# A change to a kernel

A Trainium2 kernel in raw Bass. Each change is traced through the code before it is run; then its result is given, and at the end why.

## The inputs

From the reference program:

~~~python
D_MODEL = 1024
BATCH = 1
SEQ = 256
DEPTH = 1
CHUNK = 64
Q_BLOCK = 128
HEAD_DIM = 64
D_MIX = D_MODEL
SB_HEADS = 8
SB_WIDTH = SB_HEADS * HEAD_DIM
RW_WIDTH = D_MIX - SB_WIDTH
RW_HEADS = RW_WIDTH // HEAD_DIM
DECAY_LORA = 64
AAA_LORA = 64
GATE_LORA = 128
RW_PROJ = 3 * RW_WIDTH + DECAY_LORA + AAA_LORA + GATE_LORA
PROJ_WIDTH = 3 * SB_WIDTH + RW_PROJ
D_FF = 2816
FFN_HALF = 0.5
RMS_EPS = 1e-6
LNX_EPS = 64e-5
GRID_W = 64
CTX_LEN = 256
EPS = 1e-6
N_HEADS = 8
HEAD_DIM_2 = D_MODEL // 16
QK_W = N_HEADS * 2 * HEAD_DIM_2
V_W = N_HEADS * 2 * HEAD_DIM_2
ATTN_SCALE = HEAD_DIM_2 ** -0.5
ROT_FREQS = HEAD_DIM_2 // 4
ROPE_BASE = 10000.0
LAMBDA_STD = 0.1
F_GROUPS = 4
F_GROUP_DIM = D_MODEL // 8
F_W = F_GROUPS * F_GROUP_DIM
Q_OFF = 0
K_OFF = Q_OFF + QK_W
V_OFF = K_OFF + QK_W
F_OFF = V_OFF + V_W
GA_OFF = F_OFF + F_W
GF_OFF = GA_OFF + D_MODEL
PROJ_W = GF_OFF + D_MODEL
N_GROUPS = 4
EXPERTS_PER_GROUP = 4
N_EXPERTS = N_GROUPS * EXPERTS_PER_GROUP
def setup_inputs(seed=0):
    out = dict(first_inputs(seed))
    for name, value in second_inputs(seed + 1).items():
        if name != "x":
            out[name + "_2"] = value
    return out
def setup_inputs(seed=0):
    import zlib
    import numpy as np
    out = dict(_drawn_inputs(seed))
    spreads = {}
    factors = {'sb_q_norm': 3.624,
     'sb_k_norm': 3.914,
     'rw_w2': 5.597,
     'rw_a0': 3.681,
     'rw_k_k': 4.615,
     'rw_k_a': 3.308,
     'rw_ln_w': 3.91,
     'rw_ln_b': 8.0,
     'norm_ffn2': 3.319,
     'b_mod_2': 3.524,
     'norm1_g_2': 8.0,
     'norm2_g_2': 6.545,
     'lam_q1_2': 64.0,
     'lam_k1_2': 64.0,
     'lam_q2_2': 5.192,
     'lam_k2_2': 4.702,
     'subln_g_2': 8.0,
     'b_router_group_2': 8.0,
     'b_router_expert_2': 8.0,
     'final_g_2': 8.106}
    for name, (base, spread) in spreads.items():
        noise = np.random.default_rng([zlib.crc32(name.encode()), seed]).standard_normal(out[name].shape)
        drawn = base * np.exp(spread * noise) if base else spread * noise
        out[name] = __import__('jax').numpy.asarray(drawn.astype(out[name].dtype))
    for name, factor in factors.items():
        out[name] = (out[name] * factor).astype(out[name].dtype)
    return out
~~~

## The kernel

This version passes the check below. Parts that the changes do not touch are left out, as marked.

~~~python
from contextlib import ExitStack
import numpy as np
import concourse.bass as bass
from concourse import mybir
P = 128
F32 = mybir.dt.float32
F32R = mybir.dt.float32r
U32 = mybir.dt.uint32
ACT = mybir.ActivationFunctionType
ALU = mybir.AluOpType
AX_X = mybir.AxisListType.X
T = 256
TT = T // P
D = 1024
KT = D // P
D_FF = 2816
FFC = D_FF // 256
# ... lines 18 to 109 left out
def build(nc, a, out):
    ctx = ExitStack()
    with ctx:
        shared = {
            "act_mix": [("tanh_w", 1), ("sig_g", 1), ("sig_w", 4), ("sig_a", 4), ("decays", 3), ("w_end", 1),
# ... lines 115 to 121 stand in the diff
                       ("gram_b", 4), ("gram_k", 4)],
            "pe_rms": [("sbo_ms", 2), ("y_mean", 2), ("y_var", 2)],
            "pe_tail": [("dft_1", 4), ("dft_2", 2), ("heads_ss", 4), ("logits", 1), ("places", 1), ("moe_sum", 1),
                        ("final_gain", 1)],
                        "dve_mix": [("cum", 2), ("kk_raw", 4), ("bonus_prod", 1), ("kk_unit", 1), ("b_bar", 1), ("k_bar", 1),
# ... lines 127 to 133 stand in the diff
                                  ("root", 2, ("n1", "n2", "n3", "ctx", "n4", "n5", "n6")),
                                  ("scaled", 2, ("n1", "n2", "n3", "ctx", "n4", "n5")),
                                  ("turned", 4, ("n1", "n2", "n3", "ctx", "n4", "n5")),
                                  ("cols_a", 4, ("n2", "ctx", "n4", "n5")),
                                  ("cols_v", 4, ("n2", "ctx", "n4", "n5")),
                                  ("hi", 8, ("n1", "n3")), ("lo", 8, ("n1", "n3")),
# ... lines 140 to 146 left out
        for group, events in shared.items():
            count = 0
            for name, n in events:
                base[name] = (group, count)
                count += n
        def S(name):
            group = base.get(name, (name, 0))[0]
            if group not in sems:
                sems[group] = ctx.enter_context(nc.semaphore(group))
            return sems[group]
        def W(name, n):
            before = base.get(name, (name, 0))[1]
            return S(name), n + before if before else n
        def sb(name, shape):
            return ctx.enter_context(nc.sbuf_tensor(name, shape, F32))
# ... lines 162 to 169 left out
        hall, hall_r = with_r("hall", [P, 2, KT, T])
        gb = sb("gb", [P, 2, D])
        arena, arena_r = with_r("arena", [P, 27 * 1024])
        modc = sb("modc", [P, 48])
        small = sb("small", [P, 72])
        ps = ctx.enter_context(nc.psum_tensor("ps", [P, 8, 512], F32))
# ... lines 176 to 181 left out
        def A(blk, n=1024, off=0):
            return arena[:, blk * 1024 + off:blk * 1024 + off + n]
        def AR(blk, n=1024, off=0):
            return arena_r[:, blk * 1024 + off:blk * 1024 + off + n]
# ... lines 186 to 188 left out
        def slot(n):
            return ring[:, (n % RING) * SLOT:(n % RING + 1) * SLOT]
        def cols(n):
            return slot(n).rearrange("p (k n) -> p k n", k=KT)
# ... lines 193 to 199 stand in the diff
        def n_split(n):
            return n if n < N_WIN else n - (N_FFN2 - N_WIN)
        def hi_cols(n):
            return hi(n).rearrange("p (k n) -> p k n", k=KT)
        def lo_cols(n):
            return lo(n).rearrange("p (k n) -> p k n", k=KT)
        def hi_rows(n):
            return hi(n).rearrange("p (k n) -> p k n", k=2)
        def lo_rows(n):
            return lo(n).rearrange("p (k n) -> p k n", k=2)
# ... lines 210 to 212 left out
        norm_after = {"n2": ("x1_done", 4), "n3": ("x2_done", 4), "n4": ("x3_done", 4), "n5": ("x4_done", 4)}
        N_FFN1 = 0
        N_WIN = N_FFN1 + 3 * FFC
        N_WOUT = N_WIN + 13
        N_FFN2 = N_WOUT + 4
        N_WIN2 = N_FFN2 + 3 * FFC
        N_GATES = N_WIN2 + 14
        N_FO = N_WIN2 + 22
        N_AO = N_FO + 2
        N_O2 = N_AO + 4
        N_EXP = N_O2 + 4
# ... lines 224 to 235 left out
        wmod, wmod_2 = ([A(j, 2048).rearrange("p (k n) -> p k n", k=KT) for j in js] for js in ((0, 2), (4, 6)))
        mod_acc, mod_acc_2, ctx_acc = A(4, 4096), A(8, 2048), A(10, 2048)
        mod_prod = [A(2, 2048).rearrange("p (k n) -> p k n", k=KT)] * 2
        sg = A(19).rearrange("p (b n) -> p b n", b=2)
        hid, hid_lo, hid_hi = (m.rearrange("p (b f n) -> p b f n", b=2, f=2) for m in (A(20), AR(20), AR(12)))
# ... lines 241 to 261 left out
        mix = [tiles(26), tiles(2)]
# ... lines 263 to 274 left out
        both_hi, both_lo = AR(23, 4096).rearrange("p (c k n) -> p c k n", c=2, k=KT), hall_r
# ... lines 276 to 278 left out
        f_t, four_t = tiles(14), tiles(14)
        ga, gf = (A(j, 2048).rearrange("p (k n) -> p k n", k=8) for j in (15, 17))
        rope_raw, rope_sh = ([A(j + g, 512).rearrange("p (f n) -> p f n", f=2) for g in range(2)] for j in (19, 21))
        probs = [A(19 + j).rearrange("p (i n) -> p i n", i=2) for j in range(4)]
        att = [A(23 + j).rearrange("p (t n) -> p t n", t=TT) for j in range(2)]
        att_t = [tiles(j) for j in range(2)]
        heads = A(25, 2048).rearrange("p (h n) -> p h n", h=8)
# ... lines 286 to 291 stand in the diff
        w_route, row_f = A(9, 160).rearrange("p (k n) -> p k n", k=KT), A(10, 1044)[0:1, :]
        h_sel = A(0).rearrange("p (k n) -> p k n", k=KT)
        hs, hs_t = A(1, 512), A(1, 512, 512).rearrange("p (k n) -> p k n", k=4)
        y_e = A(2)
        pick, pick_g = (A(3, 256, j).rearrange("p (t n) -> p t n", t=TT) for j in (0, 256))
        pick_t = A(3, 256, 512).rearrange("p (t n) -> p t n", t=TT)
        pos_tab, gate_tab = A(4, 132), A(4, 132, 132)
        n_rounds = A(4, 1, 264)
# ... lines 300 to 302 left out
        def banks(b0):
            return ps[:, b0:b0 + 2, :].rearrange("p b (f n) -> p (b f) n", f=2)
# ... lines 305 to 313 left out
        def _(sp):
            def load(n, src, it=None, per=0):
                if n >= RING:
                    sp.wait_ge(*W("w_used", at(n - RING + 1, it, per)))
                view = slot(n).rearrange("p (k n) -> p k n", k=src.shape[1])
# ... lines 319 to 323 left out
            def ffn(n0, tag):
                def chunk(i, it=None):
                    load(n0 + n_gate(i), c256(tag + "_gate", at(i, it, 2)), it, 6)
                    load(n0 + n_up(i), c256(tag + "_up", at(i, it, 2)), it, 6)
                    if i >= 1:
                        load(n0 + n_down(i - 1), r256(tag + "_down", at(i - 1, it, 2)), it, 6)
# ... lines 330 to 336 left out
                load(n0 + n_down(FFC - 1), r256(tag + "_down", FFC - 1))
# ... lines 338 to 342 left out
            for c in range(4):
                load(N_WOUT + c, r256("w_out", c))
            ffn(N_FFN2, "ffn2")
            W2_ORDER = (4, 5, 6, 7, 0, 1, 2, 3) + tuple(range(8, 22))
            for j, c in enumerate(W2_ORDER):
                load(N_WIN2 + j, c256("w_in_2", c))
            for c in range(2):
                load(N_FO + c, w_four[:, :, c * 512:(c + 1) * 512])
            for c in range(4):
                load(N_AO + c, c256("w_attn_out_2", c))
            for c in range(4):
                load(N_O2 + c, r256("w_out_2", c))
# ... lines 355 to 373 left out
        def _(pool):
# ... lines 375 to 404 left out
            pool.wait_ge(*W("w_used", N_FFN1 + 3 * FFC))
# ... lines 406 to 425 left out
            pool.wait_ge(*W("w_used", N_FFN2))
            modulate("2", wmod_2, 4, 0, [(mod_prod, ctx_acc), (wmod_2, mod_acc_2)])
            pool.wait_ge(*W("x4_done", 4))
# ... lines 429 to 432 left out
        def _(pe):
            def weight(n, it=None, per=0):
                pe.wait_ge(*W(f"w_in_slot{n % RING}", at(16 * (n // RING + 1), it, 16 * per // RING)))
            def split_weight(n, it=None, per=0):
                pe.wait_ge(*W("w_lo", at(n_split(n) + 1, it, per)))
            def mm(out_, lhsT, rhs, start=True, stop=True, group=False):
                return pe.matmul(out_, lhsT, rhs, start=start, stop=stop, skip_group_check=group)
            def norm_transposes(tag, b0=0, src=None):
                for t in range(TT):
                    pe.wait_ge(*W(tag + "_scaled", t + 1))
                    for k in range(KT):
                        m = pe.transpose(ps[:, b0 + k // 2, (k % 2) * T + t * P:(k % 2) * T + (t + 1) * P],
                                         (xn if src is None else src)[:, t, k * P:(k + 1) * P], ident)
                        if t == TT - 1 and k % 2:
                            m.then_inc(S(tag + "_turned"), 1)
# ... lines 448 to 450 left out
            def mm3(out_, w, h, start=True, stop=True, group=False):
                for i, j in ((0, 0), (1, 0), (0, 1)):
                    m = pe.matmul(out_, w[i], h[j], start=start and i + j == 0, stop=stop and j == 1,
                                  skip_group_check=group)
                return m
            def ffn(n0, tag):
                def half(n, bank, it, first=False):
                    split_weight(n, it, 6)
                    for f in range(2):
                        for k in range(KT):
                            if first and f == 0:
                                pe.wait_ge(*W(tag_of_norm[tag] + "_lo", k + 1))
                            m = mm3(ps[:, bank, f * T:(f + 1) * T],
                                    [w[:, k, f * P:(f + 1) * P] for w in (hi_cols(n), lo_cols(n))],
                                    [h_hi[:, k, :], h_lo[:, k, :]], start=k == 0, stop=k == KT - 1)
                    m.then_inc(S("w_used"), 1)
                def down(i, it=None):
                    n = n0 + n_down(i)
                    split_weight(n, it, 6)
                    pe.wait_ge(*W(tag + "_hidden", at(i + 1, it, 2)))
                    for f in range(2):
                        for t in range(TT):
                            for h in range(2):
                                m = mm3(ps[:, 4 + 2 * t + h, :],
                                        [z[:, i % 2, f, t * P:(t + 1) * P] for z in (hid_hi, hid_lo)],
                                        [w[:, f, h * 512:(h + 1) * 512] for w in (hi_rows(n), lo_rows(n))],
                                        start=i == 0 and f == 0, stop=i == FFC - 1 and f == 1, group=True)
                    m.then_inc(S("w_used"), 1)
                def chunk(i, it=None):
                    if i >= 2:
                        pe.wait_ge(*W(tag + "_silu", at(i - 1, it, 2)))
                    half(n0 + n_gate(i), 2 * (i % 2), it, i == 0)
                    if i >= 2:
                        pe.wait_ge(*W(tag + "_hidden", at(i - 1, it, 2)))
                    half(n0 + n_up(i), 2 * (i % 2) + 1, it)
# ... lines 486 to 494 left out
                if n0 == N_FFN2:
                    pe.wait_ge(*W("mod_kept_2", 16))
                    pe.wait_ge(*W("f2_hidden", FFC))
# ... lines 498 to 504 stand in the diff
                        for t in range(TT):
                            for h in range(2):
                                m = mm(ps[:, 4 + 2 * t + h, :], lhs(2 * c + f)[:, t * P:(t + 1) * P],
                                       rows(n0 + c)[:, f, h * 512:(h + 1) * 512],
                                       start=c == 0 and f == 0, stop=c == 3 and f == 1, group=True)
                    m.then_inc(S("w_used"), 1)
# ... lines 511 to 515 left out
            norm_transposes("n1", 4)
# ... lines 517 to 533 left out
            norm_transposes("n2")
            normed("n2")
            h_t = hall[:, 1]
            def project(j, token_major=False):
                n = N_WIN + j
                weight(n)
                if j >= 4:
                    pe.wait_ge(*W("win_copied", j - 3))
                for f in range(2):
                    for k in range(KT):
                        if token_major:
                            m = mm(ps[:, j % 4, f * 256:(f + 1) * 256], h_t[:, k, f * P:(f + 1) * P],
                                   cols(n)[:, k, :], start=k == 0, stop=k == KT - 1)
                        else:
                            m = mm(ps[:, j % 4, f * T:(f + 1) * T], cols(n)[:, k, f * P:(f + 1) * P], h_t[:, k, :],
                                   start=k == 0, stop=k == KT - 1)
                m.then_inc(S("w_used"), 1)
            lora_w, lora_a, lora_g = small_w["w2"], small_w["a2"], small_w["g2"]
            def four(b0, f, sem):
                for k in range(4):
                    m = f(ps[:, b0 + k // 2, (k % 2) * T:(k % 2 + 1) * T], k)
                    if k % 2:
                        m.then_inc(S(sem), 1)
# ... lines 557 to 579 left out
            def by_token(src, b0, sem):
                for t in range(TT):
                    for k in range(4):
                        m = pe.transpose(ps[:, b0 + t, k * P:(k + 1) * P], src[:, k, t * P:(t + 1) * P], ident)
                    m.then_inc(S(sem), 1)
# ... lines 585 to 603 left out
            def gram(src, t, b0, sem):
                for h in range(8):
# ... lines 606 to 609 left out
                    if h % 4 == 3:
                        m.then_inc(S(sem), 1)
# ... lines 612 to 661 left out
            def inv(level, t, what):
                for h in range(8):
# ... lines 664 to 666 left out
                    for q in range(2):
                        half = slice(q * CH, (q + 1) * CH)
# ... lines 669 to 690 left out
            for c in range(NCH):
                t, base = c // 2, (c % 2) * CH
                rows_ = slice(base, base + CH)
# ... lines 694 to 726 left out
            pe.wait_ge(*W("y_kept", 4))
            four(4, lambda o, k: mm(o, head_mean, y_rw[:, k, :]), "y_mean")
            pe.wait_ge(*W("y_sq", 2))
# ... lines 730 to 736 stand in the diff
            pe.wait_ge(*W("mod_cols", 3))
            pe.wait_ge(*W("f2_hidden", FFC))
            norm_transposes("ctx", 0, ctx_x)
            def product(j, group, part=slice(0, 2)):
                n = N_WIN2 + j
                split_weight(n)
                if j >= 2:
                    pe.wait_ge(*W("w2_copied", j - 1))
                b0 = 2 * (j % 2)
                if group == "v":
                    for t in range(4):
                        for k in range(KT):
                            m = mm3(ps[:, b0 + t // 2, (t % 2) * 256:(t % 2 + 1) * 256],
                                    [z[:, t // 2, k, (t % 2) * P:(t % 2 + 1) * P] for z in (both_hi, both_lo)],
                                    [hi_cols(n)[:, k, :], lo_cols(n)[:, k, :]], start=k == 0, stop=k == KT - 1)
                else:
                    for f in range(2):
                        for k in range(KT):
                            if group == "k":
                                o = ps[:, b0 + f, part.start * T:part.stop * T]
                                h = [z[:, part, k, :] for z in (both_hi, both_lo)]
                            else:
                                o = ps[:, b0, f * T:(f + 1) * T]
                                h = [z[:, 1, k, :] for z in (both_hi, both_lo)]
                            m = mm3(o, [w[:, k, f * P:(f + 1) * P] for w in (hi_cols(n), lo_cols(n))], h,
                                    start=k == 0, stop=k == KT - 1)
                if part.stop == 2:
                    m.then_inc(S("w_used"), 1)
            pe.wait_ge(*W("ctx_lo", 1))
            for j in range(2):
                product(j, "k", slice(0, 1))
            norm_transposes("n4", 4)
            pe.wait_ge(*W("n4_lo", 1))
            for j in range(2):
                product(j, "k", slice(1, 2))
# ... lines 772 to 784 left out
            pe.wait_ge(*W("lam_prod", 1))
            mm(ps[:, 1, 0:2], ones, small[:, 34:36]).then_inc(S("lam_sum"), 1)
            def weights_by_key(h):
                for t in range(TT):
# ... lines 789 to 793 left out
                    m.then_inc(S("att_turned"), 1)
# ... lines 795 to 818 left out
            pe.wait_ge(*W("dft_mid", 4))
            dft_n = C("dft_n").rearrange("p (t c n) -> p t c n", t=TT, c=2)
            for g in range(4):
                for t in range(TT):
                    for c in range(2):
                        m = mm(ps[:, 2 + g // 2, (g % 2) * T:(g % 2 + 1) * T], dft_mid[:, t, g, c * P:(c + 1) * P],
                               dft_n[:, t, c, :], start=t == 0 and c == 0, stop=t == 1 and c == 1)
                if g % 2:
                    m.then_inc(S("dft_2"), 1)
            pe.wait_ge(*W("heads_sq", 2))
            for h in range(8):
# ... lines 830 to 855 stand in the diff
            for t in range(TT):
                for k in range(KT):
                    mm(ps[:, 0, 32 * t:32 * t + 20], hall[:, 1, k, t * P:(t + 1) * P], w_route[:, k, :],
                       start=k == 0, stop=False)
                m = mm(ps[:, 0, 32 * t:32 * t + 20], ones[0:1, :], row_f[:, 1024:1044], start=False)
# ... lines 861 to 870 left out
            pe.wait_ge(*W("x4_done", 4))
            for b in range(4):
                m = mm(ps[:, 4 + b, :], zero_blk, cst[:, 0:512], stop=False, group=True)
            m.then_inc(S("gathered"), 1)
            def scatter(i):
# ... lines 876 to 878 left out
                for t in range(TT):
                    for h in range(2):
                        m = mm(ps[:, 4 + 2 * t + h, :], pick_t[:, t, :], y_e[:, h * 512:(h + 1) * 512], start=False,
                               stop=False, group=True)
# ... lines 883 to 885 left out
            with pe.Fori(0, n_r * (E // 2)) as i:
                pe.wait_ge(*W("picked", i + 1))
                for k in range(KT):
# ... lines 889 to 896 left out
                for e in range(2):
                    for w in range(2):
                        for c in range(2):
                            n = N_EXP + 4 * e + 2 * w + c
                            weight(n, i, 12)
                            for k in range(KT):
                                m = mm(ps[e * SLOTS:(e + 1) * SLOTS, w, c * 256:(c + 1) * 256],
                                       h_sel[:, k, e * SLOTS:(e + 1) * SLOTS], cols(n)[:, k, :], start=k == 0,
                                       stop=k == KT - 1)
                            m.then_inc(S("w_used"), 1)
# ... lines 907 to 916 left out
                for e in range(2):
                    for c in range(2):
                        n = N_EXP + 8 + 2 * e + c
                        weight(n, i, 12)
                        for f in range(2):
                            for h in range(2):
                                m = mm(ps[e * SLOTS:(e + 1) * SLOTS, 2 + h, :],
                                       hs_t[:, 2 * c + f, e * SLOTS:(e + 1) * SLOTS],
                                       rows(n)[:, f, h * 512:(h + 1) * 512], start=c == 0 and f == 0,
                                       stop=c == 1 and f == 1, group=True)
                        m.then_inc(S("w_used"), 1)
            scatter(n_r * (E // 2)).then_inc(S("moe_sum"), 1)
            for h in range(2):
                m = mm(ps[:, h, :], ones[0:1, :], row_f[:, h * 512:(h + 1) * 512])
            m.then_inc(S("final_gain"), 1)
        @block.scalar
        def _(act):
            def f(out_, in_, func, **kw):
                return act.activation(out_, in_, func, **kw)
# ... lines 936 to 945 left out
            def norm_cols(tag, gain, shift=None, b0=0, c=1):
                for k in range(4, 8):
                    act.wait_ge(*W(tag + "_turned", k // 2 + 1))
                    f(hall[:, c, k, :], ps[:, b0 + k // 2, (k % 2) * T:(k % 2 + 1) * T], ACT.Identity,
                      scale=gain(k), bias=shift(k) if shift else 0.0).then_inc(S(tag + "_cols_a"), 1)
# ... lines 951 to 955 left out
            def split(n, it=None, per=0):
                act.wait_ge(*W(f"w_in_slot{n % RING}", at(16 * (n // RING + 1), it, 16 * per // RING)))
                if n >= HI_RING:
                    act.wait_ge(*W("w_used", at(n - HI_RING + 1, it, per)))
                f(hi(n), slot(n), ACT.Copy).then_inc(S("w_hi"), 1)
# ... lines 961 to 976 left out
            def ffn(n0, tag):
                def chunk(i, it=None):
                    act.wait_ge(*W("w_used", at(n0 + n_gate(i) + 1, it, 6)))
# ... lines 980 to 992 left out
            for g in range(2):
                for h in range(2):
                    bank = 1 + h if g == 0 else (3 if h == 0 else 0)
                    act.wait_ge(*W("gates_summed", 2 * g + h + 1))
                    f(gb[:, g, h * 512:(h + 1) * 512], ps[:, bank, :], ACT.Copy).then_inc(S("gates_kept"), 1)
# ... lines 998 to 1002 left out
            def copy_out(j):
                act.wait_ge(*W("w_used", N_WIN + j + 1))
# ... lines 1005 to 1015 left out
                f(o, bank, ACT.Copy).then_inc(S("win_copied"), 1)
# ... lines 1017 to 1036 left out
            f(w_end, w_in_.rearrange("p k (c n) -> p k c n", n=CH)[:, :, :, CH - 1], ACT.Copy).then_inc(
# ... lines 1038 to 1041 left out
            for h in range(2):
                act.wait_ge(*W("lora_g", h + 1))
                f(g_rw[:, 2 * h:2 * h + 2, :], ps[:, 4 + h, :].rearrange("p (f n) -> p f n", f=2),
                  ACT.Copy).then_inc(S("g_copied"), 1)
# ... lines 1046 to 1057 left out
            for t in range(TT):
                act.wait_ge(*W("b_turned", t + 1))
                f(b_tok[:, t, :], ps[:, 4 + t, :], ACT.Copy).then_inc(S("b_tok"), 1)
# ... lines 1061 to 1067 left out
            for t in range(TT):
                act.wait_ge(*W("k_turned", t + 1))
                f(k_tok[:, t, :], ps[:, 6 + t, :], ACT.Copy).then_inc(S("k_tok"), 1)
# ... lines 1071 to 1102 left out
            for level in range(6):
                for t in range(TT):
# ... lines 1105 to 1109 left out
                    f(inv_x[:, 8 * t:8 * t + 8, :], ps[:, t, :].rearrange("p (i n) -> p i n", n=CH),
                      ACT.Copy).then_inc(S("x_kept"), 1)
            for c in range(NCH):
# ... lines 1113 to 1115 left out
                f(rhs_z[rows_, c % 2, :], ps[rows_, 0, :], ACT.Copy).then_inc(S("rhs_kept"), 1)
                act.wait_ge(*W("rec_y", c + 1))
                f(y_rw[:, :, c * CH:(c + 1) * CH], ps[:, 2 + c % 2, 0:256].rearrange("p (k n) -> p k n", k=4),
                  ACT.Copy).then_inc(S("y_kept"), 1)
# ... lines 1120 to 1137 left out
            def mod(j, k):
                return modc[:, 8 * j + k:8 * j + k + 1]
            def high(c, tag):
                act.wait_ge(*W(tag + "_cols_v", 4))
                act.wait_ge(*W(tag + "_cols_a", 4))
                f(both_hi[:, c], hall[:, c], ACT.Copy).then_inc(S(tag + "_high"), 1)
            split(N_WIN2)
            act.wait_ge(*W("mod_cols", 3))
            norm_cols("ctx", lambda k: mod(5, k), lambda k: mod(4, k), 0, 0)
            high(0, "ctx")
            split(N_WIN2 + 1)
            norm("n4")
            split(N_WIN2 + 2)
            norm_cols("n4", lambda k: mod(1, k), lambda k: mod(0, k), 4)
            high(1, "n4")
            halves = lambda b: ps[:, b, :].rearrange("p (f n) -> p f n", f=2)
            for j in range(22):
                act.wait_ge(*W("w_used", N_WIN2 + j + 1))
                b0 = 2 * (j % 2)
                if j < 4:
                    f(k_all[:, 2 * j:2 * j + 2, 0:T], ps[:, b0:b0 + 2, 0:T], ACT.Copy)
                if j < 8:
                    if j >= 2:
                        act.wait_ge(*W("roped", j - 1))
                    f(rope_raw[j % 2], ps[:, b0:b0 + 2, T:2 * T] if j < 4 else halves(b0),
                      ACT.Copy).then_inc(S("w2_copied"), 1)
                elif j < 12:
                    f(v_all[:, :, (j - 8) * 256:(j - 7) * 256], banks(b0), ACT.Copy).then_inc(S("w2_copied"), 1)
                else:
                    o = f_t if j < 14 else ga if j < 18 else gf
                    first = 2 * ((j - 12) % 2 if j < 14 else (j - 14) % 4)
                    f(o[:, first:first + 2, :], halves(b0), ACT.Copy).then_inc(S("w2_copied"), 1)
                if j + HI_RING < 22:
                    if j + HI_RING == 14:
                        act.wait_ge(*W("roped", 8))
                    split(N_WIN2 + j + HI_RING)
# ... lines 1174 to 1183 left out
            def keep_head(h):
                act.wait_ge(*W("att_o", h + 1))
                f(heads[:, h, :], ps[:, 1, 0:T], ACT.Copy).then_inc(S("heads_kept"), 1)
# ... lines 1187 to 1189 left out
            for h in range(8):
                if h + 1 < 8:
                    attend(h + 1)
                for t in range(TT):
                    act.wait_ge(*W("att_turned", 2 * h + t + 1))
                    if h >= 2 and t == 0:
                        act.wait_ge(*W("att_o", h - 1))
                    f(att_t[h % 2][:, :, t * P:(t + 1) * P], ps[:, 2 + t, :].rearrange("p (k n) -> p k n", k=4),
                      ACT.Copy).then_inc(S("att_t"), 1)
                if h:
                    keep_head(h - 1)
            keep_head(7)
            act.dma_start(w_route[:, :, 0:4], a["w_router_group_2"].rearrange("(k p) n -> p k n", p=P)).then_inc(
                S("route_in"), 16)
# ... lines 1204 to 1209 stand in the diff
                    f(dft_mid[:, t, 2 * g:2 * g + 2, :], halves(4 + 2 * t + g), ACT.Copy).then_inc(S("dft_mid"), 1)
            act.wait_ge(*W("heads_kept", 8))
            for j in range(2):
                f(heads_sq[:, 4 * j:4 * j + 4, :], heads[:, 4 * j:4 * j + 4, :], ACT.Square).then_inc(
                    S("heads_sq"), 1)
            for g in range(2):
                act.wait_ge(*W("dft_2", g + 1))
# ... lines 1217 to 1229 stand in the diff
            f(rt(7, 8), rt(6, 8), ACT.Exp).then_inc(S("route_exp"), 1)
            act.wait_ge(*W("route_diff", 1))
            f(rt(9, 2), rt(8, 2), ACT.Exp).then_inc(S("route_exp"), 1)
            act.wait_ge(*W("y_kept_v", 1))
            act.sem_inc(S("y_kept_a"), 1)
            act.wait_ge(*W("rounds", 1))
            n_r = act.value_load(n_rounds[0:1, 0:1].bitcast(U32), min_val=1, max_val=4)
            with act.Fori(0, n_r * (E // 2)) as i:
                act.wait_ge(*W("gathered", i * 2 + 3))
                for k in range(4, 8):
                    f(h_sel[:, k, :], ps[:, 1, (k - 4) * P:(k - 3) * P], ACT.Identity, scale=mod(3, k),
                      bias=mod(2, k)).then_inc(S("h_sel_a"), 1)
                for e in range(2):
                    half = slice(e * SLOTS, (e + 1) * SLOTS)
                    act.wait_ge(*W("w_used", i * 12 + (N_EXP + 4 * e + 2)))
                    f(hs[half, :], ps[half, 0, :], ACT.Silu).then_inc(S("hs_silu"), 1)
                act.wait_ge(*W("hs_turned", i + 1))
                f(hs_t, ps[:, 2, :].rearrange("p (k n) -> p k n", k=4), ACT.Copy).then_inc(S("hs_t"), 1)
                act.wait_ge(*W("w_used", i * 12 + (N_EXP + 12)))
                f(y_e[:, 0:512], ps[:, 2, :], ACT.Copy).then_inc(S("y_kept_a"), 1)
            act.wait_ge(*W("x5_done", 4))
            for t in range(TT):
                f(gated[:, t, :], x[:, t, :], ACT.Square, accum_out=ssum[:, t:t + 1]).then_inc(S("n6_ss"), 1)
# ... lines 1253 to 1256 left out
        def _(v):
            steps = [0]
            def link(ins):
                steps[0] += 1
                ins.then_inc(S("v_step"), 1)
                v.wait_ge(*W("v_step", steps[0]))
# ... lines 1263 to 1269 left out
            def split(n, it=None, per=0):
                v.wait_ge(*W("w_hi", at(n_split(n) + 1, it, per)))
                tt(lo(n), slot(n), hi(n), ALU.subtract).then_inc(S("w_lo"), 1)
            def norm_cols_lo(tag, gain):
                for k in range(KT):
                    v.wait_ge(*W(tag + "_hi", (k // 2 + 1) * 2))
                    stt(h_lo[:, k, :], ps[:, 4 + k // 2, (k % 2) * T:(k % 2 + 1) * T], gain(k), h_hi[:, k, :],
                        ALU.mult, ALU.subtract).then_inc(S(tag + "_lo"), 1)
            def norm_cols(tag, gain, shift=None, b0=0, c=1):
                for k in range(4):
                    v.wait_ge(*W(tag + "_turned", k // 2 + 1))
                    src = ps[:, b0 + k // 2, (k % 2) * T:(k % 2 + 1) * T]
                    o = hall[:, c, k, :]
                    if shift:
                        m = ts(o, src, gain(k), shift(k), ALU.mult, ALU.add)
                    else:
                        m = ts(o, src, gain(k), None, ALU.mult)
                    m.then_inc(S(tag + "_cols_v"), 1)
            def add_rows(tag, used, scale):
                v.wait_ge(*W("w_used", used))
                for t in range(TT):
                    for h in range(2):
                        s = slice(h * 512, (h + 1) * 512)
                        stt(x[:, t, s], ps[:, 4 + 2 * t + h, :], scale, x[:, t, s], ALU.mult, ALU.add).then_inc(
                            S(tag), 1)
            def products(tag, j, it=None):
                v.wait_ge(*W(f"wmod_in{j % 2}_{tag}", at(16 * (j // 2 + 1), it, 16 * MOD_PER_IT[tag] // 2)))
                w = (wmod if tag == "1" else wmod_2)[j % 2]
                if tag == "2":
                    if j:
                        v.wait_ge(*W("mod_kept_2", at(2 * j - 1, it, 2 * MOD_PER_IT[tag])))
                    for k in range(KT):
# ... lines 1302 to 1310 left out
            def ffn(n0, tag):
                def chunk(i, it=None):
# ... lines 1313 to 1315 left out
                    v.wait_ge(*W("w_used", at(n0 + n_up(i) + 1, it, 6)))
                    v.wait_ge(*W(tag + "_silu", at(i + 1, it, 2)))
                    if i >= 2:
                        v.wait_ge(*W("w_used", at(n0 + n_down(i - 2) + 1, it, 6)))
# ... lines 1320 to 1326 left out
                    tt(h_low, h, h_high, ALU.subtract).then_inc(S(tag + "_hidden"), 1)
# ... lines 1328 to 1380 left out
            tt(sig_w, cum, sig_w, ALU.subtract).then_inc(S("cum"), 1)
# ... lines 1382 to 1431 left out
            for sem, ab, rb, b0 in (("gram_b", ab_t, rb_t, 0), ("gram_k", ak_t, rk_t, 4)):
                for j in range(4):
                    v.wait_ge(*W(sem, j + 1))
                    src = ps[:, b0 + j, :].rearrange("p (i w n) -> p i w n", w=2, n=CH)
                    for w, o, mask in ((0, ab, "strict"), (1, rb, "incl")):
                        tt(o[:, 4 * j:4 * j + 4, :], src[:, :, w, :],
                           C(mask).unsqueeze(1).broadcast_to([P, 4, CH]), ALU.mult).then_inc(S(sem + "_masked"), 1)
# ... lines 1439 to 1487 left out
            for j in range(2):
                v.wait_ge(*W("y_mean", j + 1))
                tt(y_c[:, 2 * j:2 * j + 2, :], y_rw[:, 2 * j:2 * j + 2, :],
                   ps[:, 4 + j, :].rearrange("p (f n) -> p f n", f=2), ALU.subtract).then_inc(S("y_centred"), 1)
# ... lines 1492 to 1498 left out
            tt(mix[1], y_n, g_rw, ALU.mult).then_inc(S("rw_out"), 1)
# ... lines 1500 to 1512 left out
            split(N_WIN2)
            add_rows("x3_done", N_FFN2 + 3 * FFC, 0.5)
            def mod(j, k):
                return modc[:, 8 * j + k:8 * j + k + 1]
            l0 = VEC_AT["lam_q1_2"][0]
            tt(small[:, 34:36], vec[:, l0:l0 + 2], vec[:, l0 + 2:l0 + 4], ALU.mult).then_inc(S("lam_prod"), 1)
            ts(small[:, 44:45], V("subln_g_2"), 1.0 - LAM_INIT, None, ALU.mult).then_inc(S("head_gain"), 1)
            v.wait_ge(*W("mod_cols", 3))
            def low(c, tag):
                v.wait_ge(*W(tag + "_high", 1))
                tt(both_lo[:, c], hall[:, c], both_hi[:, c], ALU.subtract).then_inc(S(tag + "_lo"), 1)
            norm_cols("ctx", lambda k: mod(5, k), lambda k: mod(4, k), 0, 0)
            low(0, "ctx")
            split(N_WIN2 + 1)
            norm_rows("n4")
            split(N_WIN2 + 2)
            norm_cols("n4", lambda k: mod(1, k), lambda k: mod(0, k), 4)
# ... lines 1530 to 1532 left out
            for j in range(8):
                if j:
                    split(N_WIN2 + j + 2)
# ... lines 1536 to 1554 left out
            for j in range(10, 22):
                split(N_WIN2 + j)
# ... lines 1557 to 1562 left out
            def combine(n):
# ... lines 1564 to 1568 left out
                if n >= 4:
                    v.wait_ge(*W("att_turned", n - 3))
# ... lines 1571 to 1576 left out
            v.wait_ge(*W("lam_exp", 1))
            link(tt(small[:, 45:46], small[:, 33:34], small[:, 32:33], ALU.subtract))
            link(ts(small[:, 45:46], small[:, 45:46], -LAM_INIT, None, ALU.add))
            for n in range(16):
# ... lines 1581 to 1586 stand in the diff
                v.wait_ge(*W("heads_root", 2 * j + 2))
                hr = heads_rms[:, 4 * j:4 * j + 4, :]
# ... lines 1589 to 1604 stand in the diff
                else:
                    v.wait_ge(*W("w_used", used))
                for t in range(TT):
                    for h in range(2):
                        s = slice(h * 512, (h + 1) * 512)
                        link(tt(gated[:, t, s], ps[:, 4 + 2 * t + h, :], gb[:, gate, s], ALU.mult))
                        tt(x[:, t, s], x[:, t, s], gated[:, t, s], ALU.add).then_inc(S(tag), 1)
            add_gated("x4_done", 0, N_O2 + 4)
            norm_rows("n5")
            norm_cols("n5", lambda k: mod(3, k), lambda k: mod(2, k))
            r16 = lambda j: rt(j).rearrange("p (t e) -> p t e", t=TT)
            r4 = lambda j: rt(j, 8).rearrange("p (t e) -> p t e", t=TT)
            r1 = lambda j: rt(j, 2)
            b16 = lambda m: m.unsqueeze(2).broadcast_to([P, TT, 16])
            b4 = lambda m: m.unsqueeze(2).broadcast_to([P, TT, 4])
            rev16 = C("rev").unsqueeze(1).broadcast_to([P, TT, 16])
            rev4 = C("rev")[:, 0:4].unsqueeze(1).broadcast_to([P, TT, 4])
# ... lines 1622 to 1632 left out
            tt(r4(6), r4(0), b4(r1(2)), ALU.subtract).then_inc(S("route_max"), 1)
# ... lines 1634 to 1637 left out
            link(ts(rt(11, 8), rt(3, 8), 1.0, BIG, ALU.subtract, ALU.mult))
# ... lines 1639 to 1644 left out
            tt(r1(8), r1(15), r1(12), ALU.subtract).then_inc(S("route_diff"), 1)
# ... lines 1646 to 1658 left out
            link(ts(rt(21), rt(4), 1.0, 1e6, ALU.subtract, ALU.mult))
# ... lines 1660 to 1675 left out
            def build_picks(i):
                for t in range(TT):
                    for e in range(2):
                        p_ = pos_tab[:, bass.ds(i * 4 + (2 * e + t), 1)]
                        g_ = gate_tab[:, bass.ds(i * 4 + (2 * e + t), 1)]
                        s = slice(e * SLOTS, (e + 1) * SLOTS)
# ... lines 1682 to 1689 left out
            with v.Fori(0, n_r * (E // 2)) as i:
                v.wait_ge(*W("gathered", i * 2 + 2))
                for k in range(4):
                    ts(h_sel[:, k, :], ps[:, 0, k * P:(k + 1) * P], mod(3, k), mod(2, k), ALU.mult,
                       ALU.add).then_inc(S("h_sel_v"), 1)
                for e in range(2):
                    half = slice(e * SLOTS, (e + 1) * SLOTS)
                    v.wait_ge(*W("w_used", i * 12 + (N_EXP + 4 * e + 4)))
                    v.wait_ge(*W("hs_silu", i * 2 + (e + 1)))
                    tt(hs[half, :], hs[half, :], ps[half, 1, :], ALU.mult).then_inc(S("hs"), 1)
                v.wait_ge(*W("pick_turned", i + 1))
                v.tensor_copy(pick_t, ps[:, 3, 0:T].rearrange("p (t n) -> p t n", t=TT)).then_inc(S("pick_t"), 1)
                build_picks(i + 1)
                v.wait_ge(*W("w_used", i * 12 + (N_EXP + 12)))
                v.tensor_copy(y_e[:, 512:1024], ps[:, 3, :]).then_inc(S("y_kept_v"), 1)
            add_gated("x5_done", 1, sem="moe_sum")
            v.wait_ge(*W("final_gain", 1))
            for t in range(TT):
                v.wait_ge(*W("n6_root", t + 1))
                link(v.reciprocal(rstd[:, t:t + 1], rstd[:, t:t + 1]))
                stt(xn[:, t, :].rearrange("p (b n) -> p b n", b=2), x[:, t, :].rearrange("p (b n) -> p b n", b=2),
                    rstd[:, t:t + 1], ps[:, 0:2, :], ALU.mult, ALU.mult).then_inc(S("final"), 1)
# ... lines 1712 to 1725 left out
~~~

## The check

Each version is built for the chip and then run in the instruction-level simulator with its race detector on. The run must end, and the outputs must be finite and agree with the reference within bounds. A version can fail by a data race, a semaphore race, a deadlock, NaN or inf, wrong values, a read of memory that it has not written, or a refusal by the build. The simulator fills memory that was never written with NaN and refuses most reads of bytes that still belong to an earlier tile.

## Change 1, to the kernel above

~~~diff
--- before.py
+++ after.py
@@ -115,7 +115,7 @@
                         ("kk_sq", 1), ("g_copied", 2), ("kk_norm", 1), ("q_sq", 1), ("b_tok", 2), ("k_sq", 1),
                         ("q_root", 1), ("k_tok", 2), ("k_root", 1)],
             "act_rms": [("sbo_sq", 2), ("sbo_root", 1), ("y_sq", 2), ("y_root", 1)],
-            "act_tail": [("dft_mid", 4), ("heads_sq", 2), ("four_t", 2), ("heads_root", 4), ("gates_sig", 2),
+            "act_tail": [("dft_mid", 4), ("heads_sq", 2), ("heads_root", 4), ("gates_sig", 2), ("heads_hi", 2), ("y_mix_hi", 4),
                          ("route_exp", 2)],
             "pe_mix": [("lora_w", 2), ("lora_a", 2), ("lora_g", 2), ("kk_ms", 2), ("bonus_sum", 2),
                        ("v_turned", 2), ("b_turned", 2), ("k_turned", 2), ("q_ms", 2), ("k_ms", 2),
@@ -127,7 +127,7 @@
                         ("arz", 4), ("bonus_v", 1), ("v_tok", 4), ("qz", 2), ("kn", 1), ("gram_b_masked", 8),
                         ("gram_k_masked", 8)],
             "dve_out": [("sb_out", 4), ("y_centred", 2), ("rw_out", 1)],
-            "dve_tail": [("lam_prod", 1), ("head_gain", 1), ("heads_normed", 2), ("y_four", 2), ("y_mix", 4),
+            "dve_tail": [("lam_prod", 1), ("head_gain", 1), ("y_four", 2), ("y_mix", 4),
                          ("route_max", 1), ("route_diff", 1), ("chosen", 1), ("tables", 10), ("rounds", 1)],
         }
         for what, count, tags in (("ss", 2, ("n1", "n2", "n3", "ctx", "n4", "n5", "n6")),
@@ -193,7 +193,8 @@
         def rows(n):
             return slot(n).rearrange("p (k n) -> p k n", k=2)
         def hi(n):
-            blocks = (15, 13, 17) if n < N_WIN2 else (15, 0, 17) if n < N_GATES else (19, 0, 21)
+            blocks = (15, 13, 17) if n < N_WIN2 else (15, 0, 17) if n < N_GATES else (
+                (19, 0, 21) if n < N_FO else (11, 21, 6))
             return AR(blocks[n % HI_RING], SLOT)
         def lo(n):
             return ring_r[:, (n % RING) * SLOT:(n % RING + 1) * SLOT]
@@ -286,6 +287,9 @@
         heads_sq = A(23, 2048).rearrange("p (h n) -> p h n", h=8)
         heads_rms = A(19, 2048).rearrange("p (h n) -> p h n", h=8)
         dft_mid = A(2, 2048).rearrange("p (t g n) -> p t g n", t=TT, g=4)
+        four_hi, four_lo = (AR(j).rearrange("p (k n) -> p k n", k=4) for j in (13, 14))
+        heads_hi, heads_lo, y_mix_hi, y_mix_lo = (AR(j, 2048).rearrange("p (k n) -> p k n", k=8)
+                                                  for j in (23, 25, 2, 4))
         y_mix = A(4, 2048).rearrange("p (k n) -> p k n", k=8)
         gated = A(6, 2048).rearrange("p (t n) -> p t n", t=TT)
         SLOTS = 64
@@ -498,7 +502,7 @@
                     mod_columns(0, mod_acc_2)
                     mod_columns(32, ctx_acc).then_inc(S("mod_sums"), 1)
                 down(FFC - 1)
-            def out_rows(n0, lhs, tag):
+            def out_rows(n0, lhs):
                 for c in range(4):
                     weight(n0 + c)
                     for f in range(2):
@@ -730,7 +734,7 @@
             four(6, lambda o, k: mm(o, head_mean, sq[:, k, :]), "y_var")
             pe.wait_ge(*W("rw_out", 1))
             pe.wait_ge(*W("y_centred", 2))
-            out_rows(N_WOUT, lambda k: mix[k // 4][:, k % 4, :], "wout")
+            out_rows(N_WOUT, lambda k: mix[k // 4][:, k % 4, :])
             norm_transposes("n3", 4)
             ffn(N_FFN2, "f2")
             pe.wait_ge(*W("ctx_scaled", 2))
@@ -830,26 +834,40 @@
                 m = mm(ps[:, 4 + h // 2, (h % 2) * T:(h % 2 + 1) * T], ones, heads_sq[:, h, :])
                 if h % 2:
                     m.then_inc(S("heads_ss"), 1)
-            pe.wait_ge(*W("four_t", 2))
+            pe.wait_ge(*W("four_lo", 2))
             pe.wait_ge(*W("heads_kept", 8))
             for c in range(2):
-                weight(N_FO + c)
-                w = slot(N_FO + c).rearrange("p (k n) -> p k n", k=4)
+                split_weight(N_FO + c)
+                w = [z.rearrange("p (k n) -> p k n", k=4) for z in (hi(N_FO + c), lo(N_FO + c))]
                 for m_ in range(4):
                     for k in range(4):
-                        m = mm(ps[:, 2 * c + m_ // 2, (m_ % 2) * T:(m_ % 2 + 1) * T], w[:, k, m_ * P:(m_ + 1) * P],
-                               four_t[:, k, :], start=k == 0, stop=k == 3)
+                        m = mm3(ps[:, 2 * c + m_ // 2, (m_ % 2) * T:(m_ % 2 + 1) * T],
+                                [z[:, k, m_ * P:(m_ + 1) * P] for z in w], [four_hi[:, k, :], four_lo[:, k, :]],
+                                start=k == 0, stop=k == 3)
                 m.then_inc(S("w_used"), 1)
-            pe.wait_ge(*W("heads_normed", 2))
             for c in range(4):
-                weight(N_AO + c)
+                n = N_AO + c
+                split_weight(n)
                 for f in range(2):
                     for k in range(KT):
-                        m = mm(ps[:, 4 + c, f * T:(f + 1) * T], cols(N_AO + c)[:, k, f * P:(f + 1) * P],
-                               heads[:, k, :], start=k == 0, stop=k == KT - 1)
+                        if c == 0 and f == 0:
+                            pe.wait_ge(*W("heads_lo", k // 4 + 1))
+                        m = mm3(ps[:, 4 + c, f * T:(f + 1) * T],
+                                [w[:, k, f * P:(f + 1) * P] for w in (hi_cols(n), lo_cols(n))],
+                                [heads_hi[:, k, :], heads_lo[:, k, :]], start=k == 0, stop=k == KT - 1)
                 m.then_inc(S("w_used"), 1)
-            pe.wait_ge(*W("y_mix", 4))
-            out_rows(N_O2, lambda k: y_mix[:, k, :], "o2")
+            for c in range(4):
+                n = N_O2 + c
+                split_weight(n)
+                pe.wait_ge(*W("y_mix_lo", c + 1))
+                for f in range(2):
+                    for t in range(TT):
+                        for h in range(2):
+                            m = mm3(ps[:, 4 + 2 * t + h, :],
+                                    [y[:, 2 * c + f, t * P:(t + 1) * P] for y in (y_mix_hi, y_mix_lo)],
+                                    [w[:, f, h * 512:(h + 1) * 512] for w in (hi_rows(n), lo_rows(n))],
+                                    start=c == 0 and f == 0, stop=c == 3 and f == 1, group=True)
+                m.then_inc(S("w_used"), 1)
             norm_transposes("n5")
             normed("n5")
             pe.wait_ge(*W("route_in", 48))
@@ -1204,6 +1222,8 @@
             act.dma_start(w_route[:, :, 4:20], a["w_router_expert_2"].rearrange("(k p) n -> p k n", p=P)).then_inc(
                 S("route_in"), 16)
             act.dma_start(row_f, a["rows"][:, 0:1044]).then_inc(S("route_in"), 16)
+            split(N_FO)
+            act.wait_ge(*W("att_turned", 16))
             for t in range(TT):
                 for g in range(2):
                     act.wait_ge(*W("dft_1", 2 * t + g + 1))
@@ -1217,13 +1237,28 @@
                 if g == 0:
                     act.wait_ge(*W("dft_mid", 4))
                 f(four_t[:, 2 * g:2 * g + 2, :], halves(2 + g), ACT.Copy).then_inc(S("four_t"), 1)
+                act.wait_ge(*W("four_t", g + 1))
+                f(four_hi[:, 2 * g:2 * g + 2, :], four_t[:, 2 * g:2 * g + 2, :], ACT.Copy).then_inc(S("four_hi"), 1)
             act.wait_ge(*W("att_a", 16))
+            split(N_FO + 1)
             for j in range(4):
                 act.wait_ge(*W("heads_ss", j + 1))
                 f(heads_rms[:, 2 * j:2 * j + 2, :], halves(4 + j), ACT.Sqrt, scale=1.0 / P,
                   bias=EPS_COL).then_inc(S("heads_root"), 1)
             for m in (gf, ga):
                 f(m, m, ACT.Sigmoid).then_inc(S("gates_sig"), 1)
+            for n in range(N_AO, N_O2):
+                split(n)
+                if n == N_AO:
+                    for j in range(2):
+                        s4 = slice(4 * j, 4 * j + 4)
+                        act.wait_ge(*W("heads_normed", j + 1))
+                        f(heads_hi[:, s4, :], heads[:, s4, :], ACT.Copy).then_inc(S("heads_hi"), 1)
+            for c in range(4):
+                s2 = slice(2 * c, 2 * c + 2)
+                split(N_O2 + c)
+                act.wait_ge(*W("y_mix", c + 1))
+                f(y_mix_hi[:, s2, :], y_mix[:, s2, :], ACT.Copy).then_inc(S("y_mix_hi"), 1)
             norm("n5")
             norm_cols("n5", lambda k: mod(3, k), lambda k: mod(2, k))
             act.wait_ge(*W("route_max", 1))
@@ -1581,6 +1616,12 @@
                 combine(n)
                 if n + 2 < 16:
                     row_max(n + 2)
+            split(N_FO)
+            for g in range(2):
+                v.wait_ge(*W("four_hi", g + 1))
+                tt(four_lo[:, 2 * g:2 * g + 2, :], four_t[:, 2 * g:2 * g + 2, :], four_hi[:, 2 * g:2 * g + 2, :],
+                   ALU.subtract).then_inc(S("four_lo"), 1)
+            split(N_FO + 1)
             v.wait_ge(*W("heads_kept", 8))
             v.wait_ge(*W("head_gain", 1))
             for j in range(2):
@@ -1589,16 +1630,29 @@
                 link(v.reciprocal(hr, hr))
                 ho = heads[:, 4 * j:4 * j + 4, :]
                 stt(ho, ho, small[:, 44:45], hr, ALU.mult, ALU.mult).then_inc(S("heads_normed"), 1)
+                if j:
+                    split(N_AO)
+                v.wait_ge(*W("heads_hi", j + 1))
+                tt(heads_lo[:, 4 * j:4 * j + 4, :], ho, heads_hi[:, 4 * j:4 * j + 4, :], ALU.subtract).then_inc(
+                    S("heads_lo"), 1)
             v.wait_ge(*W("gates_sig", 2))
             for c in range(2):
                 v.wait_ge(*W("w_used", N_FO + c + 1))
                 tt(y_mix[:, 4 * c:4 * c + 4, :], gf[:, 4 * c:4 * c + 4, :], banks(2 * c), ALU.mult).then_inc(
                     S("y_four"), 1)
+            split(N_AO + 1)
+            split(N_AO + 2)
             for c in range(4):
                 s2 = slice(2 * c, 2 * c + 2)
+                if c == 0:
+                    split(N_AO + 3)
                 v.wait_ge(*W("w_used", N_AO + c + 1))
                 link(tt(ga[:, s2, :], ga[:, s2, :], ps[:, 4 + c, :].rearrange("p (f n) -> p f n", f=2), ALU.mult))
                 tt(y_mix[:, s2, :], y_mix[:, s2, :], ga[:, s2, :], ALU.add).then_inc(S("y_mix"), 1)
+                split(N_O2 + c)
+                v.wait_ge(*W("y_mix_hi", c + 1))
+                tt(y_mix_lo[:, s2, :], y_mix[:, s2, :], y_mix_hi[:, s2, :], ALU.subtract).then_inc(
+                    S("y_mix_lo"), 1)
             def add_gated(tag, gate, used=None, sem=None):
                 if sem:
                     v.wait_ge(*W(sem, 1))
~~~

### Trace

1. Hunks in order.
 - `act_tail`: `four_t` leaves the group; `heads_hi` (2) and `y_mix_hi` (4) join it.
 - `dve_tail`: `heads_normed` leaves the group.
 - `hi(n)`: for n >= N_FO the blocks are (11, 21, 6), 2048 columns each.
 - New views: `four_hi` 13, `four_lo` 14, `heads_hi` 23-24, `heads_lo` 25-26, `y_mix_hi` 2-3, `y_mix_lo` 4-5.
 - `out_rows` loses its tag argument.
 - PE: the FO, AO and O2 products become `mm3` on split weights, banks 0-3, 4-7 and 4-7; waits on `four_lo`, `heads_lo`, `y_mix_lo`.
 - Scalar: `split` for 105 to 114, a wait on `att_turned` 16, and copies into `four_hi`, `heads_hi`, `y_mix_hi`.
 - Vector: the matching `split` calls and subtractions.

2. Indices. FFC = 11, so N_WIN = 33, N_WOUT = 46, N_FFN2 = 50, N_WIN2 = 83, N_GATES = 97, N_FO = 105, N_AO = 107, N_O2 = 111, N_EXP = 115. Three blocks are indexed by `n % HI_RING`, and the loop `for j in range(10, 22): split(N_WIN2 + j)` ends at 104. With a ring of 3: 105 gives block 11, 106 gives 21, 107 gives 6, 108 gives 11, and 114 gives 11.

3. Group counts. Does the order of increments match the lists? Scalar increments `dft_mid`, `heads_sq`, `heads_root`, `gates_sig`, `heads_hi`, `y_mix_hi`, then `route_exp`, as listed. `four_t` now has its own semaphore, which `S(name)` creates. Vector increments `y_four`, `y_mix`, then `route_max`. This closes. The builder's semaphore total cannot be formed, but only a few names are added.

4. Split counts. `split_weight` waits for `n_split(n) + 1`, which for 105 is 105 - 17 + 1 = 89. Scalar splits 105, 106, 107 to 110, 111 to 114. Vector splits 105, 106, 107 (at j = 1), 108, 109, 110, 111 to 114. Both run in order, so the counts agree.

5. Could the split waits form a cycle? Scalar's `split(n)` needs `w_used` n - 2.
 - split(108) needs 106, so FO chunk 105 must be done. It needs `four_lo` 2 and w_lo of 105, both produced earlier by Vector.
 - split(110) needs 108, so chunk 107 must be done. It needs `heads_lo` 2, which Vector produces before `gates_sig`.
 - split(111) needs 109, so chunk 108 must be done, and Vector has split 108 before its c loop.
 - split(114) needs 112, so chunk 111 must be done. It needs `y_mix_lo` 1 and w_lo of 111, both from Vector's c = 0.
 No cycle appears.

6. Block 11: who else holds those bytes? `row_f` is `A(10, 1044)[0:1, :]`, which covers arena columns 10240 to 11283 of partition 0. Block 11 starts at 11 * 1024 = 11264. The last 20 elements of `row_f`, 11264 to 11283, are therefore the first 20 columns of `hi(105)`.
 The scalar queue reads `act.dma_start(row_f, a["rows"][:, 0:1044]).then_inc(S("route_in"), 16)` and next `split(N_FO)`. `split` waits on `w_in_slot` and `w_used` only, then writes `f(hi(n), slot(n), ACT.Copy)`. Does either wait cover the DMA? `route_in` is waited by PE at `pe.wait_ge(*W("route_in", 48))`, after all the O2 products. Nothing on the scalar queue waits for it. The Trainium skill's page "DMA: Bandwidth & Descriptors" says that the data is known to have landed only after the full semaphore increment, so issue order on the same engine gives nothing. The DMA write and the activation write to partition 0, columns 11264 to 11283, are unordered: a race on every schedule.

7. What follows from it? Vector's `lo` and PE's chunk 105 read `hi(105)` with no wait on that DMA. Splits 108, 111 and 114 overwrite the same columns later. The route product reads `row_f[:, 1024:1044]`, exactly these 20 columns, after `split(114)`, so the router bias would be weight data even if the DMA landed first. On a chip that gives wrong values behind the race.

8. FO banks. `four_lo` 2 implies both `four_hi` copies, which follow the `four_t` copies from banks 2 and 3 on the scalar side. `heads_kept` 8 covers bank 1. `four_lo` overwrites `four_t` in place after `four_hi` is made. The users of block 13 at that time are in lines left out; no finding is rested on it.

9. AO banks. PE's chunk 107 waits `heads_lo` 1 and writes bank 4. That implies `heads_normed` 1, hence `heads_root` 2, so banks 4 and 5 have been read. At k = 4 it waits `heads_lo` 2, hence `heads_root` 4, before banks 6 and 7 are touched by later chunks. `heads_hi` over `heads_sq`: Scalar has waited for `heads_ss` 4 before it. Both close.

10. O2 banks. Before, PE waited `y_mix` 4 ahead of the first product. Now it waits `split_weight(111)` and `y_mix_lo` 1, then writes `ps[:, 4 + 2 * t + h, :]` for t, h in {0, 1}, which is banks 4, 5, 6 and 7, in its first chunk.
 Vector at c = 0 reads bank 4, adds, splits 111, and increments `y_mix_lo` to 1. Only at c = 1 does it read bank 5 through `ps[:, 4 + c, :]`, and at c = 2 and 3 banks 6 and 7. Does anything hold PE until then? w_lo of 111 comes from the `split` inside c = 0. The remaining wait, `y_mix_lo` 2, stands before chunk 112. Nothing does.
 PE's writes to banks 5, 6 and 7 are unordered with Vector's reads of the AO results. The skill's page "PSUM — Partial Sum Buffer" makes TensorE against VectorE on one bank and quadrant a collision, and here the same bytes are also overwritten. This is a second data race.

11. Remaining reuse. `gated` on 6-7 is written after `w_used` 115, so after hi(113). hi(106) on 21-22 follows `att_a` 16, whose increments lie in lines left out. `y_mix_hi` on 2-3 follows `dft_2`, the last read of `dft_mid`. `y_mix_lo` is made in place after `y_mix_hi`. `heads_lo` is handled the same way.

12. Weighing. The first fault met is the scalar write of `hi(105)` against the `row_f` DMA. The second is the O2 product writing banks 5 to 7 before Vector has read them. Neither depends on a lucky order, since no semaphore connects the pairs. Overwritten router bias comes after both. The forecast is a data race.

Verdict before the run: it fails with a data race (chance of passing: 3 in 100).

### Result

The version failed with a data race.

~~~text
RaceCondition: Single-core race (core 0)
WRITE(arena_r_51) without proper synchronization with prior op WRITE(arena) that updates route_in to 48, but this WRITE only waited on route_in >= 0. The prior op is SDMA packets on HWDGE queue of Activation (qActDynamicHW) engines 0 (#12 on engine 0).
Prior Instruction I-7086 : ACT DMACopy out=[dt.float32@arena_set+10240:[[27648, 1], [1, 1044]]] in=[dt.float32@in_rows_set:[[1044, 1], [1, 1044]]] queue=qActDynamicHW mode=Copy oob_is_err=True cce_op=AluOpType.bypass single_packet=False ant_dge_precooked=True  update:S[route_in]+=16
Current Instruction I-7089 : ACT Activation wait:S[w_used]>=103 out=[dt.float32r@arena_r_51_set+11264:[[27648, 128], [1, 2048]]] in=[dt.float32@ring_set+6144:[[12288, 128], [1, 2048]], 0, 1, 0] func=ActivationFunctionType.Copy  update:S[w_hi]++1
~~~

## Trying a fix

Step 6 found it: I-7086 is the `row_f` DMA to `arena` 10240, 1044 columns; I-7089 is `split(N_FO)` at 11264, waiting only on `w_used` 103. `row_f` must end by 11264. Step 10's banks also need `y_mix` 4 before chunk 111.

~~~diff
--- before.py
+++ after.py
@@ -294,5 +294,5 @@
         gated = A(6, 2048).rearrange("p (t n) -> p t n", t=TT)
         SLOTS = 64
-        w_route, row_f = A(9, 160).rearrange("p (k n) -> p k n", k=KT), A(10, 1044)[0:1, :]
+        w_route, row_f = A(9, 160).rearrange("p (k n) -> p k n", k=KT), A(9, 1044, 1004)[0:1, :]
         h_sel = A(0).rearrange("p (k n) -> p k n", k=KT)
         hs, hs_t = A(1, 512), A(1, 512, 512).rearrange("p (k n) -> p k n", k=4)
@@ -857,4 +857,5 @@
                                 [heads_hi[:, k, :], heads_lo[:, k, :]], start=k == 0, stop=k == KT - 1)
                 m.then_inc(S("w_used"), 1)
+            pe.wait_ge(*W("y_mix", 4))
             for c in range(4):
                 n = N_O2 + c
~~~

`row_f` now covers 10220 to 11263, clear of `w_route` (to 9375) and of `hi(105)`. `y_mix` 4 follows Vector's last AO bank read and comes before its `split(114)`, so the wait closes no cycle: `split(113)` needs only chunk 110. The risk is the 20 columns taken from the end of block 9 and the use of blocks 6, 11 and 13, whose other holders are partly left out. A pass is likely. Chance of passing: 80 in 100.

The patched version passed the check.

The pass bears out moving `row_f`. The `y_mix` 4 wait was never tested alone, though the code needs it for banks 5 to 7; the patched version was not run on a chip. Together they cure both faults and keep the splits. Chunk 111 can no longer run beside Vector's bank reads at c = 1 to 3; that overlap was the second fault. That the last 20 columns of block 9 are free rests on left-out lines, with the pass behind it.

## Why change 1 failed

The deciding rule comes from the Trainium skill's page "DMA: Bandwidth & Descriptors": only the full semaphore count shows that the data has landed. Before the change `hi` never used block 11 and the FO, AO and O2 weights were not split, so no split write reached `row_f`.

A chip would be harmed too. The DMA may land late over the weights, and any of splits 105, 108, 111 and 114 that writes after it overwrites `row_f[:, 1024:1044]`, the router row read after them.

For the second fault the rule is that a product must be ordered with another engine's reads of the same bank and quadrant, and may overwrite what they read only after the last of them. `y_mix` 4 gave that order before the change, since each `y_mix` increment follows Vector's read of one AO bank. `y_mix_lo` 1 covers bank 4 alone.

The trace in hindsight. The forecast was right. Step 6 decided it, with the exact pair and the 20 columns. The result bears out the ring of 3 assumed in step 2, since the wait is `w_used` >= 103 = 105 - 2.

Step 10's second race was never reported by a run, but the code supports it, and the patched version puts back the wait on `y_mix` 4 that closes it. Step 7's overwritten bias was not seen by itself either. Steps 8 and 11 leave block 13 and the `att_a` increments to left-out lines; the pass of the patched version shows no fault there.

To carry over. When a change gives arena blocks to new staging copies, compare their column ranges with every view there by its full length, including one-partition views that spill past their block. For each overlap with a DMA destination, look for an order after that DMA's full count and after the last read of what it brought. Here a wait on `route_in` before the splits would have ended the reported race, but the splits would still have overwritten the router row. When a wait is replaced by a finer one, check that it still covers every bank that the next product writes.
